# Two modulated layers with attention, pooling, convolution and indexed key selection

A Trainium2 kernel in raw Bass, and a series of changes to it. Each change is traced through the code, then its result is given.

The kernel carries a 256-token, 2048-wide sequence through two modulated layers, with activations held transposed in `X`. Weight slabs stream by DMA into four half-slab slots of `raw`, and slab 12 into `Y`; from slab 12 on the scalar and vector engines split them into high and low parts, and PE multiplies them into the PSUM banks. Beside this, the modulation is built in twelve pieces: SP loads units, the vector engine adds them into two `acc` slots that the pool engine clears, and PE reduces each piece. Layer 1 also scores keys for selection from `QI`, `KW` and `KI` through `logits`. Counting semaphores such as `pe_half`, `ada_done`, `mod_sum`, `z_free` and `acc_zero` order all five engines.

## The inputs

The reference program's inputs, by name, type and shape:

~~~text
x: float32 [1, 256, 2048]
c: float32 [1, 2048]
norm_g: float32 [2, 2048]
ada_w: float32 [2, 2048, 6144]
ada_b: float32 [2, 6144]
w_out: float32 [2, 2048, 2048]
ev_w_in: float32 [1, 2048, 6144]
pool_w: float32 [1, 4, 256, 256]
pool_scale: float32 [1, 1024]
moba_qn: float32 [1, 128]
moba_kn: float32 [1, 128]
od_w_in: float32 [1, 2048, 7752]
dsa_qn: float32 [1, 128]
dsa_kn: float32 [1, 128]
conv_w: float32 [1, 31, 1024]
conv_b: float32 [1, 1024]
conv_ln_g: float32 [1, 1024]
conv_ln_b: float32 [1, 1024]
~~~

## The kernel

This version passes the check below. Parts that the changes do not touch are left out, as marked.

~~~python
from contextlib import ExitStack
import concourse.bass as bass
from concourse import mybir
F32 = mybir.dt.float32
F32R = mybir.dt.float32r
ALU = mybir.AluOpType
ACT = mybir.ActivationFunctionType
AX_X = mybir.AxisListType.X
P = 128
D_MODEL = 2048
SEQ = 256
HALF = D_MODEL // 2
KC = D_MODEL // P
HC = HALF // P
QT = SEQ // P
EPS = 1e-6
BIG = 2.56e32
NEG_INF = -1e30
DSA_SEL = SEQ // 4
IDX_HEADS = 8
IDX_DIM = 64
CONV_WIDTH = 31
PAD = CONV_WIDTH - 1
KEYS = P + SEQ
U0, Q0, V0, G0, O0 = 0, 8, 24, 32, 48
AB1, QI1, KW1, Q1, V1, G1, O1 = 64, 80, 84, 85, 101, 109, 125
N_SLABS = 141
AHEAD = 2
K0, K1 = Q0 + 8, Q1 + 8
PIECE = 1024
UNITS = D_MODEL // P
GROUP = 4
FIRST = 4 * UNITS
PIECES = [("h", 0, 0), ("h", 0, 1), ("h", 0, 2), ("h", 0, 3), ("h", 1, 0), ("h", 1, 1), ("gate", 0, 0),
          ("gate", 0, 1), ("h", 1, 2), ("h", 1, 3), ("gate", 1, 0), ("gate", 1, 1)]
UNIT_RATES = ((10, 34, 2), (34, 45, 1), (45, 47, 2), (47, 48, 1), (48, 62, 2),
              (62, 70, 1), (70, 72, 2), (110, 111, 2), (112, 113, 2), (115, 117, 1), (121, 125, 1), (125, 132, 2))
H_PIECE = {0: (0, 1, 2, 3), 1: (4, 5, 8, 9)}
GATE = {0: 6, 1: 10}
WIDE = (12, 8)
UNSPLIT = WIDE[0]
C_C = 0
C_NORM = C_C + KC
C_ADAB = C_NORM + 2 * KC
C_PSC = C_ADAB + len(PIECES) * HC
C_QK = C_PSC + HC
C_CW = C_QK + 4
C_CB = C_CW + HC * CONV_WIDTH
C_LG = C_CB + HC
C_LB = C_LG + HC
N_PAR = C_LB + HC
def shift_col(layer, j):
    return HC * H_PIECE[layer][j // GROUP] + 4 * (j % GROUP // 2) + 2 + j % 2
# ... lines 54 to 71 left out
def build(nc, xT, params, pool_w, w_slabs, ada_units, x1_dram, outT):
    ctx = ExitStack()
    with ctx:
        def sb(name, shape, dt=F32):
            return ctx.enter_context(nc.sbuf_tensor(name, shape, dt))
        def sem(name):
            return ctx.enter_context(nc.semaphore(name))
# ... lines 79 to 87 left out
        X = sb("X", [P, KC, SEQ])
        V = sb("V", [P, QT, HALF])
        Y = sb("Y", [P, HC, SEQ])
        U = sb("U", [P, HC, PAD + SEQ])
        T = sb("T", [P, 2, SEQ])
        SG = sb("SG", [P, 2, SEQ])
        SP = sb("SP", [P, 2, KEYS])
        PTs = sb("PTs", [P, 2, KEYS])
        KD = sb("KD", [P, QT, P])
        D = sb("D", [P, KEYS])
        MK = sb("MK", [P, KEYS])
        DS = sb("DS", [P, 2, KEYS])
        ident = sb("ident", [P, P])
        ones = sb("ones", [P, P])
        QI = sb("QI", [P, IDX_HEADS // 2, SEQ])
        KW = sb("KW", [P, SEQ])
        KI = sb("KI", [P, SEQ])
# ... lines 105 to 121 left out
        psum = [ctx.enter_context(nc.psum_tensor(f"bank{i}", [P, 512], F32)) for i in range(8)]
        Z, S, PT, O, M, XB = psum[0:2], psum[2:4], psum[4], psum[5], psum[6], psum[7]
        squares = SP[:, 0, 0:SEQ]
        VX = V[:].rearrange("p a (b t) -> p (a b) t", t=SEQ)
        KT = X[:, HC:2 * HC, :].rearrange("p a t -> p (a t)").rearrange("p (q n) -> p q n", q=QT)
        PW = V[:].rearrange("p a (b c) -> p (a b) c", c=512).rearrange("p g (k n) -> p g k n", k=2)
# ... lines 128 to 137 left out
        ada_done = sem("ada_done")
        acc_zero = sem("acc_zero")
        mod_sum = sem("mod_sum")
        half_sum = sem("half_sum")
        mod_done = sem("mod_done")
        cexp = sem("cexp")
# ... lines 144 to 155 left out
        q_read = sem("q_read")
        s_read = sem("s_read")
        xr_done = sem("xr_done")
        h_done = sem("h_done")
        hhi_done = sem("hhi_done")
        hlo_done = sem("hlo_done")
        qk_stat = sem("qk_stat")
        tanh_done = sem("tanh_done")
        gated = sem("gated")
        ghi_done, glo_done = sem("ghi_done"), sem("glo_done")
        gain_ready = sem("gain_ready")
        xr_in = [sem(f"xr_in{i}") for i in range(4)]
        store = [sem(f"store{i}") for i in range(4)]
        last_store = sem("last_store")
        d_ready, pool_mm, pool_out = sem("d_ready"), sem("pool_mm"), sem("pool_out")
        kdiag, kb_done, kmul = sem("kdiag"), sem("kb_done"), sem("kmul")
        ds_ready, scored, s_added, max_done = sem("ds_ready"), sem("scored"), sem("s_added"), sem("max_done")
        exp_done, p_scaled, pt_done, pt_copied = sem("exp_done"), sem("p_scaled"), sem("pt_done"), sem("pt_copied")
        pv_done, o_copied = sem("pv_done"), sem("o_copied")
        u_done = sem("u_done")
        wt_done, wi_ready = sem("wt_done"), sem("wi_ready")
        ki_in, cm_ready = sem("ki_in"), sem("cm_ready")
        logit, relu, score, mask_ready = sem("logit"), sem("relu"), sem("score"), sem("mask_ready")
        conv_seq = sem("conv_seq")
        mean_mm, ln_sub, ln_sq, var_mm = sem("mean_mm"), sem("ln_sub"), sem("ln_sq"), sem("var_mm")
        ln_mul, ln_act, ln_out = sem("ln_mul"), sem("ln_act"), sem("ln_out")
        N_TAPS = HC * CONV_WIDTH
        block = ctx.enter_context(nc.Block())
        def run(eng, w0, w1, step):
            with eng.Fori(0, (w1 - w0) // 2) as t:
                step(w0, t)
                step(w0 + 1, t)
            if (w1 - w0) % 2:
                step(w1 - 1, None)
        def now(w, t):
            return w if t is None else w + 2 * t
        def unit_slot(n):
            return n % 8 if n < FIRST else n % 4
        def unit_uses(n, t):
            uses = n // 8 + 1 if n < FIRST else FIRST // 8 + (n - FIRST) // 4 + 1
            return uses if t is None else uses + t
        def unit_at(n):
            slot = unit_slot(n)
# ... lines 199 to 203 left out
        def half_slot(w, half):
            return (2 * w + half) % 4
        def half_uses(w, half, t):
            n = (2 * w + half) // 4 + 1
            return n if t is None else n + t
        def x_written(eng, layer, count):
            last = (O0, O1)[layer] + count - 1
            for w in (last - 1, last):
                eng.wait_ge(z_free[w % 2], w // 2 + 2)
        def wide(s):
            return (Z[0], Z[1], S[0], S[1], PT, XB)[s // 2][:, s % 2 * SEQ:(s % 2 + 1) * SEQ]
        def flat(ap):
            return ap.rearrange("p a t -> p (a t)")
        def bank_uses(w, t):
            return w // 2 if t is None else w // 2 + t
        def spare_half(half):
            return Y[:, 4 * half:4 * half + 4, :].rearrange("p a (b n) -> p (a b) n", n=P)
        def load_spare(eng):
            eng.wait_ge(ada_done, FIRST + 4)
            for half in range(2):
                eng.dma_start(spare_half(half), w_slabs[UNSPLIT:UNSPLIT + 1, :, 8 * half:8 * half + 8, :]
                              .rearrange("a p k n -> p (a k) n")).then_inc(y_in[half], 16)
        def load_slab(eng, w, t):
            for half in range(2):
                slot = half_slot(w, half)
                if w == UNSPLIT + 2:
                    eng.wait_ge(pe_half, 2 * (w - 2) + half + 1)
                    eng.sem_inc(raw_in[slot], 16)
                elif w > UNSPLIT:
                    eng.wait_ge(lo_done, 2 * now(w, t) + half + 1)
                    if w == UNSPLIT + 1:
                        eng.wait_ge(pe_half, 2 * w + half + 1)
                elif w >= 2:
                    eng.wait_ge(pe_half, 2 * w + half + 1)
                k0 = K0 if w < V0 else K1
                if k0 <= w < k0 + HC:
                    second = (w - k0) % 2
                    k = 8 * second + 4 * half
                    eng.dma_start(raw[:, slot].rearrange("p (a k) n -> p a (k n)", a=2),
                                  w_slabs[bass.ds(now(w - second, t), 2), :, k:k + 4, :]
                                  .rearrange("a p k n -> p a (k n)")).then_inc(raw_in[slot], 16)
                    continue
                eng.dma_start(raw[:, slot], w_slabs[bass.ds(now(w, t), 1), :, 8 * half:8 * half + 8, :]
                              .rearrange("a p k n -> p (a k) n")).then_inc(raw_in[slot], 16)
        @block.sync
        def _(sp):
# ... lines 250 to 252 left out
            def load_units(n, count, t):
                for u in range(count):
                    unit = n + u if t is None else n + u + 4 * t
                    if n >= FIRST:
                        sp.wait_ge(ada_done, unit + 1)
                    elif unit >= 8:
                        sp.wait_ge(ada_done, unit - 3)
                    sp.dma_start(unit_at(n + u), ada_units[bass.ds(unit, 1)].rearrange("a p n -> p (a n)"))\
                      .then_inc(ada_in[unit_slot(n + u)], 16)
            load_units(0, 6, None)
            sp.dma_start(X[:], xT).then_inc(x_in, 16)
            def load_halves(p):
                for n in range(UNITS):
                    unit, half, u = UNITS * p + n, n // 8, n % 8
                    sp.wait_ge(ada_done, unit - 3)
                    sp.dma_start(unit_at(unit).rearrange("p (a n) -> p a n", a=2),
                                 ada_units[UNITS * p + 2 * u:UNITS * p + 2 * u + 2, :,
                                           PIECE // 2 * half:PIECE // 2 * (half + 1)]
                                 .rearrange("a p n -> p a n")).then_inc(ada_in[unit_slot(unit)], 16)
            load_units(6, 2 * UNITS - 6, None)
            load_halves(2)
# ... lines 274 to 282 left out
            def step(w, t):
                load_slab(sp, w + AHEAD, t)
                load_units(*units_at(w), t)
# ... lines 286 to 299 left out
        def _(pool):
            n = [0]
            def own(ins):
                n[0] += 1
                ins.then_inc(pool_self, 1)
                pool.wait_ge(pool_self, n[0])
            pool.memset(acc[:, 0, :], 0.0).then_inc(acc_zero, 1)
            pool.memset(acc[:, 1, :], 0.0).then_inc(acc_zero, 1)
            pool.memset(tab[:], 1.0).then_inc(const, 1)
            pool.memset(ones[:], 1.0).then_inc(const, 1)
# ... lines 310 to 313 left out
            pool.iota(rc[:], pattern=[[1, 16]], base=1, channel_multiplier=0,
                      allow_small_or_imprecise_dtypes=True).then_inc(const, 1)
            for c0, c1, q0 in ((0, P, 0), (P, KEYS, P)):
                own(pool.iota(D[:, c0:c1], pattern=[[1, c1 - c0]], base=-q0, channel_multiplier=-1,
# ... lines 318 to 320 left out
            def clear(piece):
                pool.wait_ge(mod_sum, piece - 1)
                pool.memset(acc[:, piece % 2, :], 0.0).then_inc(acc_zero, 1)
            def slopes(layer, heads=range(HC)):
                mask = D if layer == 0 else MK
                for h in heads:
                    a = HC * layer + h
                    if a >= 2:
                        pool.wait_ge(s_added, a - 1)
                    pool.tensor_scalar(DS[:, a % 2, :], mask[:], 2.0 ** -(h + 1), None, ALU.mult)\
                        .then_inc(ds_ready, 1)
# ... lines 332 to 350 left out
            def store_x(layer, m):
                x_written(pool, layer, 4 * (m + 1))
                pool.dma_start((x1_dram if layer == 0 else outT)[:, 4 * m:4 * m + 4, :],
                               X[:, 4 * m:4 * m + 4, :]).then_inc(store[m], 16)
# ... lines 355 to 363 left out
            clear(7)
            slopes(0, range(2, HC))
            load_x(0, 2)
            load_x(0, 3)
            own(pool.memset(PTs[:, 0, :], 0.0))
            for c0, c1, q0 in ((0, P, 0), (P, KEYS, P)):
                pool.affine_select(out=PTs[:, 0, c0:c1], in_=PTs[:, 0, c0:c1], compare_op=ALU.is_ge,
                                   fill=NEG_INF, base=q0, pattern=[[-1, c1 - c0]],
                                   channel_multiplier=1).then_inc(cm_ready, 1)
            clear(8)
            pool.wait_ge(pt_done, HC)
            add_square(0)
            add_square(1)
            clear(9)
            for m in range(3):
                for j in range(4 * m + 2, 4 * m + 6):
                    add_square(j)
                store_x(0, m)
            clear(10)
            store_x(0, 3)
            clear(11)
            pool.wait_ge(z_free[KW1 % 2], KW1 // 2 + 2)
            pool.dma_start(KI[IDX_DIM:2 * IDX_DIM, :], KW[0:IDX_DIM, :]).then_inc(ki_in, 16)
            pool.wait_ge(mask_ready, 1)
            slopes(1)
            for m in range(4):
                pool.wait_ge(store[m], 16)
            load_x(1, 2)
            load_x(1, 3)
            load_x(1, 0)
            load_x(1, 1)
            for m in range(3):
                store_x(1, m)
            for m in range(3):
                pool.wait_ge(store[m], 32)
        @block.scalar
        def _(act):
            act.sem_inc(pe_half, 4)
            act.sem_inc(hi_done, 2 * UNSPLIT)
            n = [0]
            def own(ins):
                n[0] += 1
                ins.then_inc(act_seq, 1)
                act.wait_ge(act_seq, n[0])
            def hi(w, t, halves=(0, 1)):
                for half in halves:
                    slot = half_slot(w, half)
                    if w == UNSPLIT:
                        act.wait_ge(y_in[half], 16)
                        act.activation(whi[:, slot], spare_half(half), ACT.Copy).then_inc(hi_done, 1)
                        continue
                    act.wait_ge(raw_in[slot], 16 * half_uses(w, half, t))
                    if w >= UNSPLIT + 2:
                        act.wait_ge(pe_half, 2 * now(w, t) + half + 1)
                    act.activation(whi[:, slot], raw[:, slot], ACT.Copy).then_inc(hi_done, 1)
            def product(w, t):
                act.wait_ge(pe_half, 2 * now(w, t) + 2 + 4)
            def root(i, cols):
                act.wait_ge(var_ready, i + 1)
                act.activation(st[:, 1, 0:cols], st[:, 0, 0:cols], ACT.Sqrt).then_inc(root_done, 1)
            def square_x(i, j):
                if i >= 2:
                    act.wait_ge(stat_done, i - 1)
                act.activation(T[:, i % 2, :], X[:, j, :], ACT.Square).then_inc(sq_done, 1)
            def full_h(chunks):
                for j in chunks:
                    col = shift_col(0, j)
                    act.wait_ge(xr_done, j + 1)
                    act.activation(X[:, j, :], X[:, j, :], ACT.Identity, bias=mod[:, col:col + 1])\
                       .then_inc(h_done, 1)
                    act.wait_ge(h_done, j + 1)
                    act.activation(hhi[:, j, :], X[:, j, :], ACT.Copy).then_inc(hhi_done, 1)
# ... lines 436 to 441 left out
            def step_qk(w, t, q0, kind, layer):
                hi(w + AHEAD, t)
                evict_qk(w, t, q0, kind, layer)
# ... lines 445 to 478 left out
            def round_gated(w, t, g0, layer):
                c = now(w, t) - g0
                act.wait_ge(gated, KC * layer + c + 1)
                act.activation(ghi[:, bass.ds(c, 1), :].rearrange("p a t -> p (a t)"), SG[:, w % 2, :],
                               ACT.Copy).then_inc(ghi_done, 1)
            def step_g(w, t, g0, layer):
                hi(w + AHEAD, t)
                tanh_gate(w, t, g0, layer)
                round_gated(w - 1, t, g0, layer)
            def attend(layer, i):
# ... lines 489 to 499 left out
                if 0 <= i - 1 < HC:
                    a = HC * layer + i - 1
                    act.wait_ge(pt_done, a + 1)
                    if a >= 2:
                        act.wait_ge(pv_done, a - 1)
                    act.activation(PTs[:, a % 2, :], PT[:, 0:KEYS], ACT.Copy).then_inc(pt_copied, 1)
                if 0 <= i - 2 < HC:
                    a = HC * layer + i - 2
                    act.wait_ge(pv_done, a + 1)
                    act.activation(X[:, i - 2, :], O[:, 0:SEQ], ACT.Copy).then_inc(o_copied, 1)
                if 0 <= i < HC:
                    a = HC * layer + i
                    act.wait_ge(max_done, a + 1)
                    for q, (c0, c1) in enumerate(((0, P), (P, KEYS))):
                        e = act.activation(SP[:, a % 2, c0:c1], SP[:, a % 2, c0:c1], ACT.Exp,
                                           bias=nm[:, a % 2, q:q + 1], accum_out=ls[:, a % 2, q:q + 1])
                        e.then_inc(exp_done, 1)
# ... lines 517 to 521 left out
                                   scale=par[:, C_PSC + j:C_PSC + j + 1]).then_inc(pool_out, 1)
            def warm(func):
                act.activation(tab[:], tab[:], func)
            act.wait_ge(par_in, 16)
            act.activation(ctmp[:], par[:, C_C:C_C + KC], ACT.Exp, scale=-1.0).then_inc(cexp, 1)
            for l in range(2):
                own(act.activation(qgain[:, l:l + 1], par[:, C_QK + 2 * l:C_QK + 2 * l + 1], ACT.Copy,
                                   scale=float(P) ** -0.5))
            act.activation(lnh[:], par[:, C_LG:C_LG + 2 * HC], ACT.Copy, scale=0.5).then_inc(act_seq, 1)
            n[0] += 1
            act.wait_ge(const, 1)
            warm(ACT.Sqrt)
            act.wait_ge(x_in, 16)
            for j in range(KC):
                square_x(j, j)
            root(0, QT)
            act.wait_ge(ada_in[unit_slot(12)], 16 * unit_uses(12, None))
            load_slab(act, 0, None)
            load_slab(act, 1, None)
            act.wait_ge(spread, 1)
            act.activation(DS[:, 0, 0:SEQ], XB[:, 0:SEQ], ACT.Copy).then_inc(r_copied, 1)
            for c0, c1, slabs in ((0, 2, (2,)), (2, 4, (3, 4)), (4, 8, (5, 6)), (8, 10, (7,)), (10, 12, (8, 9))):
                full_h(range(c0, c1))
                for w in slabs:
                    load_slab(act, w, None)
            full_h(range(12, 14))
            full_h(range(14, 16))
            hi(12, None)
            act.wait_ge(pe_half, 2 * WIDE[0] + 4)
            act.wait_ge(hlo_done, KC)
            for s in range(8):
                read = act.activation(U[:, s, PAD:PAD + SEQ], wide(s), ACT.Copy)
                if s < 4:
                    read.then_inc(z_free[s // 2], 3)
                else:
                    read.then_inc(s_read, 1)
                if s == 1:
                    hi(13, None)
            for i in range(4):
                act.activation(X[:, i, :], wide(8 + i), ACT.Copy, scale=qgain[:, 0:1])
                act.activation((T, SG)[i // 2][:, i % 2, :], wide(8 + i), ACT.Square).then_inc(q_read, 1)
            hi(14, None)
            act.wait_ge(qk_stat, 4)
            evict_qk(12, None, Q0, "q", 0)
            step_qk(13, None, Q0, "q", 0)
            step_qk(14, None, Q0, "q", 0)
# ... lines 568 to 594 left out
            def step_o0(w, t):
                hi(w + AHEAD, t, (0,))
                square_new(w - O0 - 1, t)
                hi(w + AHEAD, t, (1,))
# ... lines 599 to 646 left out
            def step_qi(w, t):
                hi(w + AHEAD, t)
                product(w, t)
                act.activation(QI[:, bass.ds(now(w, t) - QI1, 1), :].rearrange("p a t -> p (a t)"),
                               Z[w % 2][:, 0:SEQ], ACT.Copy).then_inc(z_free[w % 2], 1)
            run(act, QI1, KW1, step_qi)
            hi(KW1 + AHEAD, None)
            product(KW1, None)
            act.activation(KW[:], Z[KW1 % 2][:, 0:SEQ], ACT.Copy).then_inc(z_free[KW1 % 2], 1)
            step_qk(85, None, Q1, "q", 1)
            for w in range(86, 94):
# ... lines 658 to 662 left out
                hh = w - 86
                act.wait_ge(logit, hh + 1)
                if hh >= 2:
                    act.wait_ge(score, 2 * (hh - 1))
                act.activation(SP[:, hh % 2, :], S[hh % 2][:, 0:KEYS], ACT.Relu,
                               scale=float(IDX_DIM) ** -0.5).then_inc(relu, 1)
            for w in range(94, V1):
                hi(w + AHEAD, None)
# ... lines 671 to 705 left out
        def _(pe):
# ... lines 707 to 709 left out
            def keep_warm(count, bank=PT):
                for _ in range(count):
                    mm(bank[:, 0:P], ones[:], ident[:], start=True, stop=True)
# ... lines 713 to 778 left out
            def slab_h(w, t):
                slab(w, t, hhi, hlo)
            def slab_g(w, t):
                slab(w, t, ghi, glo)
            def by_token(bank, chunk, first, last):
                for q in range(QT):
                    ins = mm(bank[:, q:q + 1], chunk[:, q * P:(q + 1) * P], ones[:, 0:1],
                             start=(first and q == 0), stop=last, skip_group_check=True)
                return ins
            def x_stat(i, runtime=None):
                pe.wait_ge(sq_done, (i if runtime is None else runtime) + 1)
                by_token(M, T[:, i % 2, :], i % KC == 0, i % KC == KC - 1).then_inc(stat_done, 1)
            def spread_token(i):
                pe.wait_ge(diag_ready, i + 1)
                for q in range(QT):
                    ins = mm(XB[:, q * P:(q + 1) * P], ones[:], KD[:, q, :], start=True, stop=True)
                ins.then_inc(spread, 1)
            def reduce_part(p, j, half=False):
                if j == 0 and not half:
                    pe.wait_ge(ada_done, UNITS * (p + 1) + 4)
                    if p >= 1:
                        pe.wait_ge(mod_done, p)
# ... lines 801 to 806 left out
            def reduce_piece(p):
                for j in range(HC):
                    reduce_part(p, j)
            def with_piece(p):
                return lambda c: c < HC and reduce_part(p, c)
# ... lines 812 to 817 left out
            def pool_product(g):
# ... lines 819 to 827 left out
                ins.then_inc(pool_mm, 1)
            def slab_v(w, v0, keys=False):
                pair, second = (w - v0) // 2, (w - v0) % 2
                b = (v0 + pair) % 2
# ... lines 832 to 853 left out
            def attend(layer, v0, w):
# ... lines 855 to 863 left out
                if 0 <= i < HC:
# ... lines 865 to 868 left out
                    if a >= 2:
                        pe.wait_ge(s_added, a - 1)
                    keys = KT[:, :, i * P:(i + 1) * P]
                    mm(S[a % 2][:, 0:P], X[:, i, 0:P], keys[:, 0, :], start=True, stop=True)
                    mm(S[a % 2][:, P:KEYS].rearrange("p (a n) -> p a n", a=2), X[:, i, P:SEQ], keys,
                       start=True, stop=True)\
                        .then_inc(scored, 1)
                if 0 <= i - 1 < HC:
# ... lines 877 to 880 left out
                    else:
                        pe.wait_ge(pool_out, HC)
                    for keys in range(0, KEYS, P):
                        ins = nc.tensor.transpose(PT[:, keys:keys + P], SP[:, a % 2, keys:keys + P], ident[:])
                    ins.then_inc(pt_done, 1)
                if 0 <= i - 2 < HC:
                    a, h = HC * layer + i - 2, i - 2
                    pe.wait_ge(pt_copied, a + 1)
                    b = (v0 + h // 2) % 2
                    pe.wait_ge(z_free[b], (v0 + 1 - b) // 2 + 1 + 2 * (h // 4 + 1))
                    pe.wait_ge(mod_done, 6 if layer == 0 else 10)
                    if a:
                        pe.wait_ge(o_copied, a)
                    mm(O[:, 0:SEQ], V[:, 0, h * P:(h + 1) * P], PTs[:, a % 2, 0:SEQ], start=True, stop=False)
                    mm(O[:, P:SEQ], V[:, 1, h * P:(h + 1) * P], PTs[:, a % 2, SEQ:KEYS],
                       start=False, stop=True).then_inc(pv_done, 1)
            def logits(hh):
                c, p0 = hh // 2, IDX_DIM * (hh % 2)
                keys = KW if p0 == 0 else KI
                if hh == 0:
                    pe.wait_ge(z_free[KW1 % 2], KW1 // 2 + 2)
                    pe.wait_ge(s_read, 8)
                if hh == 1:
                    pe.wait_ge(ki_in, 16)
                if hh >= 2:
                    pe.wait_ge(relu, hh - 1)
                mm(S[hh % 2][:, 0:P], QI[p0:p0 + IDX_DIM, c, 0:P], keys[p0:p0 + IDX_DIM, 0:P],
                   start=True, stop=True)
                mm(S[hh % 2][:, P:KEYS], QI[p0:p0 + IDX_DIM, c, P:SEQ], keys[p0:p0 + IDX_DIM, :],
                   start=True, stop=True).then_inc(logit, 1)
            pe.wait_ge(const, 3)
            for i in range(KC):
                x_stat(i)
            halved = (2, 3)
            def reduce_half(p, half):
                pe.wait_ge(ada_done, UNITS * p + 8 * (half + 1) + 4)
                if not half:
                    pe.wait_ge(mod_done, p)
                for j in range(4 * half, 4 * half + 4):
                    ins = reduce_part(p, j, half=True)
                if not half:
                    ins.then_inc(half_sum, 1)
            for c in range(12):
                p = c // GROUP
                if c % GROUP == 0 and p not in halved:
                    reduce_piece(p)
                    if p == 0:
                        spread_token(0)
                    keep_warm(6, M)
                if c % GROUP == GROUP - 1 and p + 1 in halved:
                    reduce_half(p + 1, 0)
                if c % GROUP == 1 and p in halved:
                    reduce_half(p, 1)
                unsplit_chunk(c)
            unsplit_chunk(12)
            unsplit_chunk(13)
            pe.wait_ge(ada_done, UNITS * 4 + 4)
            for j in range(4, HC):
                reduce_part(3, j)
# ... lines 940 to 942 left out
            def slab_stat(q0):
                def step(w, t):
                    slab_h(w, t)
                    qk_stats(w - 1, t, q0)
                return step
# ... lines 948 to 1005 left out
            for q in range(QT):
                ins = nc.tensor.transpose(XB[:, q * P:(q + 1) * P], KW[:, q * P:(q + 1) * P], ident[:])
            ins.then_inc(wt_done, 1)
            for w in range(86, K1):
                slab_stat(Q1)(w, None)
# ... lines 1011 to 1042 left out
        def _(dve):
            n = [0]
            def seq(ins):
                n[0] += 1
                ins.then_inc(dve_seq, 1)
            def settle():
                dve.wait_ge(dve_seq, n[0])
            def lo(w, t, halves=(0, 1)):
                for half in halves:
                    s = half_slot(w, half)
                    dve.wait_ge(hi_done, 2 * now(w, t) + half + 1)
                    source = spare_half(half) if w == UNSPLIT else raw[:, s]
                    dve.tensor_tensor(wlo[:, s], source, whi[:, s].bitcast(F32), ALU.subtract)\
                        .then_inc(lo_done, 1)
            def add_units(first, count, t):
                for u in range(count):
                    unit = first + u if t is None else first + u + 4 * t
                    p = first // UNITS
                    k = unit - UNITS * p
                    dve.wait_ge(ada_in[unit_slot(first + u)], 16 * unit_uses(first + u, t))
                    dve.wait_ge(ada_done, unit + 4)
                    dve.scalar_tensor_tensor(acc[:, p % 2, :], unit_at(first + u), cact[:, bass.ds(k, 1)],
                                             acc[:, p % 2, :], ALU.mult, ALU.add).then_inc(ada_done, 1)
            def units(w, t):
                first, count = units_at(w)
                if count:
                    if t is None and first % UNITS == 0:
                        dve.wait_ge(acc_zero, first // UNITS + 1)
                    add_units(first, count, t)
            def half_units(first, count):
                for unit in range(first, first + count):
                    u, p, half = unit % UNITS, unit // UNITS, PIECE // 2
                    out = acc[:, p % 2, PIECE // 2 * (u // 8):PIECE // 2 * (u // 8 + 1)]
                    k = 2 * (u % 8)
                    dve.wait_ge(ada_in[unit_slot(unit)], 16 * unit_uses(unit, None))
                    dve.wait_ge(ada_done, unit + 4)
                    seq(dve.scalar_tensor_tensor(out, unit_at(unit)[:, 0:half], cact[:, k:k + 1], out,
                                                 ALU.mult, ALU.add))
                    settle()
                    dve.scalar_tensor_tensor(out, unit_at(unit)[:, half:], cact[:, k + 1:k + 2], out,
                                             ALU.mult, ALU.add).then_inc(ada_done, 1)
            def keep_cols(p, c0, c1):
                return dve.tensor_tensor(mod[:, p * HC + c0:p * HC + c1], O[:, c0:c1],
                                         par[:, C_ADAB + p * HC + c0:C_ADAB + p * HC + c1], ALU.add)
            def keep_piece(p, first=0):
                dve.wait_ge(mod_sum, p + 1)
                keep_cols(p, first, HC).then_inc(mod_done, 1)
            def gain_cols(layer, g, h0, h1):
                p, j = H_PIECE[layer][g], GROUP * g + 2 * h0
                col = C_NORM + KC * layer + j
                scales = mod[:, p * HC + 4 * h0:p * HC + 4 * h1].rearrange("p (h c) -> p h c", c=4)[:, :, 0:2]
                out, gain = (a.rearrange("p (h c) -> p h c", c=2) for a in (
                    hgain[:, j:j + 2 * (h1 - h0)], par[:, col:col + 2 * (h1 - h0)]))
                return dve.scalar_tensor_tensor(out, scales, 1.0, gain, ALU.add, ALU.mult)
            def make_gain(layer, g, h0=0):
                dve.wait_ge(mod_done, H_PIECE[layer][g] + 1)
                gain_cols(layer, g, h0, 2).then_inc(gain_ready, 1)
            def rsqrt(i, cols, src, count, keys=None):
                a, s, r, y = (st[:, k, 0:cols] for k in (0, 1, 2, 3))
                if keys is not None:
                    parts = a.rearrange("p (q n) -> p q n", q=QT)
                    seq(dve.tensor_scalar(parts[:, :, HC:KC], keys, 1.0 / count, EPS, ALU.mult, ALU.add))
                    a, src = parts[:, :, 0:HC], src.rearrange("p (q n) -> p q n", q=QT)[:, :, 0:HC]
                    settle()
                dve.tensor_scalar(a, src, 1.0 / count, EPS, ALU.mult, ALU.add).then_inc(var_ready, 1)
                a = st[:, 0, 0:cols]
                dve.wait_ge(root_done, i + 1)
                seq(dve.reciprocal(r, s))
                settle()
                seq(dve.tensor_tensor(y, r, r, ALU.mult))
                settle()
                seq(dve.scalar_tensor_tensor(st[:, 4, 0:cols], y, -0.5, a, ALU.mult, ALU.mult))
                settle()
                seq(dve.scalar_tensor_tensor(rr[:, 0:cols], st[:, 4, 0:cols], 1.5, r, ALU.add, ALU.mult))
                settle()
            def token_diag():
                for q in range(QT):
                    ins = dve.tensor_scalar(KD[:, q, :], ident[:], rr[:, q:q + 1], None, ALU.mult)
                ins.then_inc(diag_ready, 1)
            def norm_x(layer, j):
                if layer or j not in (8, 9, 12, 13):
                    dve.wait_ge(gain_ready, 4 * layer + j // GROUP + 1)
                if layer and j % 4 == 0:
                    dve.wait_ge(store[j // 4], 16)
                factors = (DS[:, 0, 0:SEQ], XB[:, 0:SEQ])[layer]
                dve.scalar_tensor_tensor(X[:, j, :], X[:, j, :], hgain[:, j:j + 1], factors,
                                         ALU.mult, ALU.mult).then_inc(xr_done, 1)
            def lower_h(layer, j):
                col = shift_col(layer, j)
                dve.wait_ge(xr_done, KC * layer + j + 1)
                dve.wait_ge(hhi_done, KC * layer + j + 1)
                if layer == 0:
                    dve.tensor_tensor(hlo[:, j, :], X[:, j, :], hhi[:, j, :].bitcast(F32), ALU.subtract)\
                       .then_inc(hlo_done, 1)
                    return
                dve.scalar_tensor_tensor(hlo[:, j, :], X[:, j, :], mod[:, col:col + 1],
                                         hhi[:, j, :].bitcast(F32), ALU.add, ALU.subtract).then_inc(hlo_done, 1)
            def make_h(layer, chunks, lead=2):
                for i in range(len(chunks) + lead):
                    if i < len(chunks):
                        norm_x(layer, chunks[i])
                    if i >= lead:
                        lower_h(layer, chunks[i - lead])
# ... lines 1146 to 1205 left out
            def attend(layer, i):
# ... lines 1207 to 1227 left out
                if 0 <= i < HC:
                    settle()
                    dve.wait_ge(s_added, a0(layer, i) + 1)
                    for q, (c0, c1) in enumerate(((0, P), (P, KEYS))):
# ... lines 1232 to 1235 left out
                        else:
                            seq(ins)
            def a0(layer, i):
                return HC * layer + i
            def divide(layer, i):
                if 0 <= i < HC:
                    a = HC * layer + i
                    dve.wait_ge(exp_done, 2 * (a + 1))
                    seq(dve.reciprocal(rl[:, i % 2, :], ls[:, i % 2, :]))
                    settle()
                    for q, (c0, c1) in enumerate(((0, P), (P, KEYS))):
                        ins = dve.tensor_scalar(SP[:, i % 2, c0:c1], SP[:, i % 2, c0:c1], rl[:, i % 2, q:q + 1],
                                                None, ALU.mult)
                        ins.then_inc(p_scaled, 1)
# ... lines 1250 to 1252 left out
                for j, k in plan.get(w, ()):
                    wcol = C_CW + j * CONV_WIDTH + k
                    if k == 0:
                        dve.wait_ge(u_done, max(4, j + 1))
                        ins = dve.tensor_scalar(Y[:, j, :], U[:, j, 0:SEQ], par[:, wcol:wcol + 1],
                                                par[:, C_CB + j:C_CB + j + 1], ALU.mult, ALU.add)
                    else:
                        dve.wait_ge(conv_seq, taps[0] - 1)
                        ins = dve.scalar_tensor_tensor(Y[:, j, :], U[:, j, k:k + SEQ], par[:, wcol:wcol + 1],
                                                       Y[:, j, :], ALU.mult, ALU.add)
                    ins.then_inc(conv_seq, 1)
                    taps[0] += 1
            dve.wait_ge(cexp, 1)
            seq(dve.tensor_scalar(ctmp[:], ctmp[:], 1.0, None, ALU.add))
            settle()
            seq(dve.reciprocal(ctmp[:], ctmp[:]))
            settle()
            seq(dve.tensor_tensor(cact[:], ctmp[:], par[:, C_C:C_C + KC], ALU.mult))
            dve.wait_ge(const, 5)
            seq(dve.reciprocal(rc[:], rc[:]))
            settle()
            def first_half(p):
                dve.wait_ge(half_sum, (2, 3).index(p) + 1)
                seq(keep_cols(p, 0, 4))
                settle()
                seq(gain_cols(0, p, 0, 1))
                settle()
                norm_x(0, GROUP * p)
                norm_x(0, GROUP * p + 1)
            def second_half(p):
                keep_piece(p, first=4)
                make_gain(0, p, h0=1)
                norm_x(0, GROUP * p + 2)
                norm_x(0, GROUP * p + 3)
            def whole(p):
                keep_piece(p)
                make_gain(0, p)
                for j in range(GROUP * p, GROUP * (p + 1)):
                    norm_x(0, j)
            dve.wait_ge(acc_zero, 1)
            add_units(0, 16, None)
            dve.wait_ge(stat_done, KC)
            rsqrt(0, QT, M[:, 0:QT], D_MODEL)
            token_diag()
            dve.wait_ge(acc_zero, 2)
            add_units(UNITS, 1, None)
            dve.wait_ge(r_copied, 1)
            whole(0)
            add_units(UNITS + 1, 15, None)
            dve.wait_ge(acc_zero, 3)
            half_units(2 * UNITS, 1)
            whole(1)
            half_units(2 * UNITS + 1, 7)
            half_units(2 * UNITS + 8, 1)
            first_half(2)
            half_units(2 * UNITS + 9, 7)
            dve.wait_ge(acc_zero, 4)
            half_units(48, 1)
            second_half(2)
            half_units(49, 7)
            half_units(56, 1)
            for j in range(6):
                lower_h(0, j)
            first_half(3)
            half_units(57, 7)
            second_half(3)
            for j in range(6, 14):
                lower_h(0, j)
            lower_h(0, 14)
            lower_h(0, 15)
            def plain(w, t):
                lo(w + AHEAD, t, (0,))
                units(w, t)
                lo(w + AHEAD, t, (1,))
            plain(10, None)
            plain(11, None)
            plain(12, None)
            dve.wait_ge(z_free[0], WIDE[0] // 2 + 1)
            pool_branch(0)
            plain(13, None)
            dve.wait_ge(z_free[1], WIDE[0] // 2 + 1)
            pool_branch(1)
            run(dve, 14, 16, plain)
            plain(16, None)
            dve.wait_ge(s_read, 4)
            pool_branch(2)
            plain(17, None)
            pool_branch(3)
            dve.wait_ge(acc_zero, 6)
            run(dve, 18, 20, plain)
            run(dve, 20, 22, plain)
            keep_piece(4)
            run(dve, 22, V0, plain)
            def attention_step(w, v0, g0, layer, more=None):
# ... lines 1347 to 1366 left out
            def step_g(g0, layer):
                def step(w, t):
                    plain(w, t)
                    split_gated(w - 1, t, g0, layer)
                    gate(w, t, g0, layer)
                return step
# ... lines 1373 to 1457 left out
            for w in range(AB1 + WIDE[1], 117):
# ... lines 1459 to 1483 left out
                if w == 85:
                    dve.wait_ge(wt_done, 1)
                    seq(dve.tensor_scalar(wi[:], XB[:, 0:SEQ].rearrange("p (a b) -> p a b", a=QT)
                                          [:, :, IDX_DIM:IDX_DIM + IDX_HEADS],
                                          float(IDX_HEADS) ** -0.5, None, ALU.mult))
                    settle()
                if 86 <= w < 94:
                    hh = w - 86
                    dve.wait_ge(relu, hh + 1)
                    if hh == 0:
                        dve.wait_ge(cm_ready, 2)
                    else:
                        dve.wait_ge(score, 2 * hh)
                    for q, (c0, c1) in enumerate(((0, P), (P, KEYS))):
                        dve.scalar_tensor_tensor(PTs[:, 0, c0:c1], SP[:, hh % 2, c0:c1], wi[:, q, hh:hh + 1],
                                                 PTs[:, 0, c0:c1], ALU.mult, ALU.add).then_inc(score, 1)
                if 94 <= w < 98:
                    if w == 94:
# ... lines 1502 to 1538 left out
def kernel(**inputs):
    import numpy as np
    import concourse.bacc as bacc
    from concourse.bass_utils import run_bass_kernel_spmd
    def slabs(w):
        k, n = w.shape
        return w.reshape(k // P, P, n // P, P).transpose(2, 1, 0, 3)
    def cols(v):
        return v.reshape(-1, P).T
# ... lines 1548 to 1559 left out
    def by_token(v):
        return v.reshape(HC // 2, 2, P, KC, P).transpose(0, 2, 3, 1, 4).reshape(HC // 2, P, 2, KC, P)\
            .transpose(0, 2, 1, 3, 4).reshape(HC, P, KC, P)
    def wide(first):
        return first.transpose(2, 0, 1, 3).reshape(len(first), KC, P, P).transpose(0, 2, 1, 3)
    w_slabs = np.concatenate([wide(w_slabs[:WIDE[0]]), w_slabs[WIDE[0]:V0], by_token(w_slabs[V0:G0]), w_slabs[G0:AB1],
# ... lines 1566 to 1574 left out
    def two_rows(units):
        return units.reshape(UNITS // 2, 2, P, 2, PIECE // 2).transpose(3, 0, 2, 1, 4).reshape(UNITS, P, PIECE)
# ... lines 1577 to 1594 left out
    args = [nc.dram_tensor(name, a.shape, F32, kind="ExternalInput").ap() for name, a in arrays.items()]
    args.append(nc.dram_tensor("x1_dram", (P, KC, SEQ), F32, kind="Internal").ap())
    args.append(nc.dram_tensor("outT", (P, KC, SEQ), F32, kind="ExternalOutput").ap())
# ... lines 1598 to 1602 left out
~~~

## The check

Each version is built for the chip and then run in the instruction-level simulator with its race detector on. The run must end, and the outputs must be finite and agree with the reference within bounds. A version can fail by a data race (a PSUM bank conflict among them), a semaphore race, a deadlock, NaN or inf, wrong values, a read of memory that it has not written, or a refusal by the build. The simulator fills memory that was never written with NaN and refuses most reads of bytes that still belong to an earlier tile.

## Change 1, to the kernel above

~~~diff
--- before.py
+++ after.py
@@ -174,6 +174,7 @@
         pv_done, o_copied = sem("pv_done"), sem("o_copied")
         u_done = sem("u_done")
         wt_done, wi_ready = sem("wt_done"), sem("wi_ready")
+        key_pad = sem("key_pad")
         ki_in, cm_ready = sem("ki_in"), sem("cm_ready")
         logit, relu, score, mask_ready = sem("logit"), sem("relu"), sem("score"), sem("mask_ready")
         conv_seq = sem("conv_seq")
@@ -382,8 +383,12 @@
             clear(10)
             store_x(0, 3)
             clear(11)
+            pool.wait_ge(acc_zero, len(PIECES))
+            pool.memset(KI[0:IDX_DIM, :], 0.0).then_inc(key_pad, 1)
             pool.wait_ge(z_free[KW1 % 2], KW1 // 2 + 2)
             pool.dma_start(KI[IDX_DIM:2 * IDX_DIM, :], KW[0:IDX_DIM, :]).then_inc(ki_in, 16)
+            pool.wait_ge(wt_done, 1)
+            pool.memset(KW[IDX_DIM:2 * IDX_DIM, :], 0.0).then_inc(key_pad, 1)
             pool.wait_ge(mask_ready, 1)
             slopes(1)
             for m in range(4):
@@ -900,14 +905,13 @@
                 if hh == 0:
                     pe.wait_ge(z_free[KW1 % 2], KW1 // 2 + 2)
                     pe.wait_ge(s_read, 8)
+                    pe.wait_ge(key_pad, 2)
                 if hh == 1:
                     pe.wait_ge(ki_in, 16)
                 if hh >= 2:
                     pe.wait_ge(relu, hh - 1)
-                mm(S[hh % 2][:, 0:P], QI[p0:p0 + IDX_DIM, c, 0:P], keys[p0:p0 + IDX_DIM, 0:P],
-                   start=True, stop=True)
-                mm(S[hh % 2][:, P:KEYS], QI[p0:p0 + IDX_DIM, c, P:SEQ], keys[p0:p0 + IDX_DIM, :],
-                   start=True, stop=True).then_inc(logit, 1)
+                mm(S[hh % 2][:, 0:P], QI[:, c, 0:P], keys[:, 0:P], start=True, stop=True)
+                mm(S[hh % 2][:, P:KEYS], QI[:, c, P:SEQ], keys[:], start=True, stop=True).then_inc(logit, 1)
             pe.wait_ge(const, 3)
             for i in range(KC):
                 x_stat(i)
~~~

The change has the pool engine zero `KI[0:IDX_DIM]` and `KW[IDX_DIM:2 * IDX_DIM]`, signalling `key_pad`, and makes `logits` contract over all 128 partitions. Two things are to be checked: whether every reader of the upper rows of `KW` has finished before the `memset` of them, and whether the two pool increments of `key_pad` are ordered as its waiters and the race detector require.

PE transposes both halves of `KW` into `XB` and puts `wt_done` on the last transpose, ahead of its slabs from 86 on, where head `w - 86` begins. The Trainium skill (TensorE: Matmul & The Clock Gate) states that matmuls complete in program order, so `pool.wait_ge(wt_done, 1)` covers both reads. The vector engine takes `wi` from `XB`, and the DMA into `KI` reads `KW[0:IDX_DIM, :]` only. No reader of the old rows 64–127 of `KW` is left when they are zeroed.

`key_pad` receives one increment from the `KI` fill and one from the `KW` fill. Its only waiter is `pe.wait_ge(key_pad, 2)`; two is the total, so either completion order serves. The fills cover partitions 0–63 and 64–127 and share none. `clear(11)` covers all 128, and `pool.wait_ge(acc_zero, len(PIECES))` sees it finished first. `slopes(1)`, also on all 128, waits for `mask_ready`, which comes after the scores of every head and so after PE's wait for both fills.

Each matmul now meets keys over zeros in `KW`, or zeros over keys in `KI`, so the other head's 64 rows of `QI` add zero.

Verdict: it passes the check.

Result: the version passed the check.

## Change 2, on top of change 1

~~~diff
--- before.py
+++ after.py
@@ -388,7 +388,9 @@
             pool.wait_ge(z_free[KW1 % 2], KW1 // 2 + 2)
             pool.dma_start(KI[IDX_DIM:2 * IDX_DIM, :], KW[0:IDX_DIM, :]).then_inc(ki_in, 16)
             pool.wait_ge(wt_done, 1)
+            pool.wait_ge(key_pad, 1)
             pool.memset(KW[IDX_DIM:2 * IDX_DIM, :], 0.0).then_inc(key_pad, 1)
+            pool.wait_ge(key_pad, 2)
             pool.wait_ge(mask_ready, 1)
             slopes(1)
             for m in range(4):
@@ -910,8 +912,10 @@
                     pe.wait_ge(ki_in, 16)
                 if hh >= 2:
                     pe.wait_ge(relu, hh - 1)
-                mm(S[hh % 2][:, 0:P], QI[:, c, 0:P], keys[:, 0:P], start=True, stop=True)
-                mm(S[hh % 2][:, P:KEYS], QI[:, c, P:SEQ], keys[:], start=True, stop=True).then_inc(logit, 1)
+                mm(S[hh % 2][:, 0:P], QI[p0:p0 + IDX_DIM, c, 0:P], keys[p0:p0 + IDX_DIM, 0:P],
+                   start=True, stop=True)
+                mm(S[hh % 2][:, P:KEYS], QI[p0:p0 + IDX_DIM, c, P:SEQ], keys[p0:p0 + IDX_DIM, :],
+                   start=True, stop=True).then_inc(logit, 1)
             pe.wait_ge(const, 3)
             for i in range(KC):
                 x_stat(i)
~~~

The change returns the matmuls of `logits` to `IDX_DIM` partitions per head, keeps both zero fills, and puts pool waits on `key_pad` before and after the second one. Two things are to be checked: whether each pool wait on `key_pad` is met by increments already issued, and whether the rows of `QI`, `KW` and `KI` from `p0` on are complete when each head reads them.

`pool.memset(KI[0:IDX_DIM, :], 0.0)` carries the first `key_pad` increment and stands ahead of `pool.wait_ge(key_pad, 1)`. The `KW` fill carries the second and stands directly ahead of `pool.wait_ge(key_pad, 2)`. The counts 1 and 2 equal the increments issued by then. The `KW` fill also needs `wt_done`, which PE gives before its slabs from 86 on, where the heads start. Neither wait closes a circle.

Even heads read rows 0–63 of `QI` and `KW`; odd heads read rows 64–127 of `QI` and `KI`. The scalar engine writes `QI` at slabs 80–83 and `KW` at slab 84, in one FIFO queue. The `KW` copy brings `z_free[0]` to 84 // 2 + 2 = 44, the count PE waits for at head 0. The upper rows of `KI` come from the DMA, and head 1 waits for its full `ki_in` of 16. Later heads follow both waits.

The zeroed rows, `KI[0:IDX_DIM]` and `KW[IDX_DIM:2 * IDX_DIM]`, are read by no matmul of `logits`.

Verdict: it passes the check.

Result: the version passed the check.

## Change 3, on top of change 1

~~~diff
--- before.py
+++ after.py
@@ -383,7 +383,6 @@
             clear(10)
             store_x(0, 3)
             clear(11)
-            pool.wait_ge(acc_zero, len(PIECES))
             pool.memset(KI[0:IDX_DIM, :], 0.0).then_inc(key_pad, 1)
             pool.wait_ge(z_free[KW1 % 2], KW1 // 2 + 2)
             pool.dma_start(KI[IDX_DIM:2 * IDX_DIM, :], KW[0:IDX_DIM, :]).then_inc(ki_in, 16)
~~~

The change removes the pool engine's wait for `acc_zero` to reach `len(PIECES)` ahead of the `memset` of `KI[0:IDX_DIM, :]`. Two things are to be checked: whether that `memset` is safe while the `memset` of `clear(11)` may still be running, and whether the two `memset` increments of `key_pad` stay ordered as the race detector requires.

`clear(11)` writes `acc[:, 1, :]` on all 128 partitions; the `KI` fill writes other bytes on partitions 0–63. Q7 cores 0–3 serve those partitions in both, and each core takes its instructions in order, so the `KI` fill is safe. `key_pad` gets two increments, and its only waiter, PE, asks for 2, so their order does not matter.

The `KW` fill is the third place. It starts at partition 64, and the cores are counted from an instruction's first partition, so core 0 writes 64–79. In `clear(11)` core 4 writes those partitions. The Trainium skill (GPSIMD Engine Reference) states that consecutive Pool instructions are no barrier between cores.

The waits in between are `z_free[0]` at 44, from the scalar engine, and `wt_done`, from PE ahead of slab 86. The vector engine asks for `acc_zero` 12 only at unit 176, and `UNIT_RATES` has reached 64 + 104 = 168 units by slab 110. Nothing tells the pool engine that `clear(11)` is done, so two cores may write partitions 64–79 at once.

Verdict: it fails with a data race.

Result: the version failed with a data race.

~~~text
RaceCondition: Serialization hazard (Pool instruction with Q7 core 4 writing SBUF partitions 64-79 then Pool instruction with Q7 core 0 writing SBUF partitions 64-79): the earlier instruction is Pool instruction #61 and engine Pool is only synchronized with Pool instructions through #59 when the current instruction issues; two Q7 cores both reading, or both writing, the same 16 SBUF partitions at the same time can corrupt data and hang the Pool engine (seen on trn2 hardware). Make the Pool engine wait for the earlier instruction's completion before it issues the current one.
Earlier instruction:
I-1160 :  PL Memset wait:S[mod_sum]>=10 out=[dt.float32@acc_set+1024:[[2048, 128], [1, 1024]]] mode=Const constant=0  update:S[acc_zero]++1
Current instruction:
[cut]
~~~

## Change 4, on top of change 1

~~~diff
--- before.py
+++ after.py
@@ -383,12 +383,13 @@
             clear(10)
             store_x(0, 3)
             clear(11)
-            pool.wait_ge(acc_zero, len(PIECES))
             pool.memset(KI[0:IDX_DIM, :], 0.0).then_inc(key_pad, 1)
             pool.wait_ge(z_free[KW1 % 2], KW1 // 2 + 2)
             pool.dma_start(KI[IDX_DIM:2 * IDX_DIM, :], KW[0:IDX_DIM, :]).then_inc(ki_in, 16)
             pool.wait_ge(wt_done, 1)
+            pool.wait_ge(key_pad, 1)
             pool.memset(KW[IDX_DIM:2 * IDX_DIM, :], 0.0).then_inc(key_pad, 1)
+            pool.wait_ge(key_pad, 2)
             pool.wait_ge(mask_ready, 1)
             slopes(1)
             for m in range(4):
~~~

The change removes the pool engine's wait on `acc_zero` before the `KI` `memset` and adds pool waits on `key_pad` before and after the `KW` `memset`. Two things are to be checked: whether the `KI` `memset` needs no ordering after `clear(11)`, and whether the two increments of `key_pad` are ordered for every wait on it.

`clear(11)` zeroes `acc[:, 1, :]` on 128 partitions, and the next fill zeroes `KI[0:IDX_DIM, :]` on partitions 0–63. The bytes differ. Q7 cores 0–3 write partitions 0–63 in both, and each core works in order, so no two cores meet on the same 16 partitions. The `KI` fill needs no wait.

Until the `KW` fill is issued, only the `KI` fill can bring `key_pad` to 1, so `pool.wait_ge(key_pad, 1)` is that fill's completion. The Trainium skill (GPSIMD Engine Reference) states that a Pool instruction completes only when all eight cores are done, idle ones answering too. Each core has then passed its share of `clear(11)`. This orders the `KW` fill, whose partitions 64–79 belong to core 0 but belonged to core 4 in `clear(11)`.

`key_pad` at 2 needs the `KW` fill's own increment. PE's wait for 2 thus means both fills, and the pool engine reaches `slopes(1)`, which writes `DS` on 128 partitions, only after that count.

Verdict: it passes the check.

Result: the version passed the check.

## Change 5, on top of change 4

~~~diff
--- before.py
+++ after.py
@@ -383,6 +383,7 @@
             clear(10)
             store_x(0, 3)
             clear(11)
+            pool.wait_ge(acc_zero, len(PIECES))
             pool.memset(KI[0:IDX_DIM, :], 0.0).then_inc(key_pad, 1)
             pool.wait_ge(z_free[KW1 % 2], KW1 // 2 + 2)
             pool.dma_start(KI[IDX_DIM:2 * IDX_DIM, :], KW[0:IDX_DIM, :]).then_inc(ki_in, 16)
@@ -1276,55 +1277,48 @@
             dve.wait_ge(const, 5)
             seq(dve.reciprocal(rc[:], rc[:]))
             settle()
-            def first_half(p):
-                dve.wait_ge(half_sum, (2, 3).index(p) + 1)
-                seq(keep_cols(p, 0, 4))
+            def group_of_h(g, unit):
+                j = GROUP * g
+                keep_piece(g)
+                make_gain(0, g)
+                norm_x(0, j)
+                norm_x(0, j + 1)
+                unit(0)
+                lower_h(0, j)
+                norm_x(0, j + 2)
+                unit(1)
+                lower_h(0, j + 1)
+                norm_x(0, j + 3)
+                unit(2)
+                lower_h(0, j + 2)
+                unit(3)
+                lower_h(0, j + 3)
+            def first_half():
+                dve.wait_ge(half_sum, 1)
+                seq(keep_cols(3, 0, 4))
                 settle()
-                seq(gain_cols(0, p, 0, 1))
+                seq(gain_cols(0, 3, 0, 1))
                 settle()
-                norm_x(0, GROUP * p)
-                norm_x(0, GROUP * p + 1)
-            def second_half(p):
-                keep_piece(p, first=4)
-                make_gain(0, p, h0=1)
-                norm_x(0, GROUP * p + 2)
-                norm_x(0, GROUP * p + 3)
-            def whole(p):
-                keep_piece(p)
-                make_gain(0, p)
-                for j in range(GROUP * p, GROUP * (p + 1)):
-                    norm_x(0, j)
+                make_h(0, range(12, 14))
             dve.wait_ge(acc_zero, 1)
             add_units(0, 16, None)
             dve.wait_ge(stat_done, KC)
             rsqrt(0, QT, M[:, 0:QT], D_MODEL)
             token_diag()
-            dve.wait_ge(acc_zero, 2)
-            add_units(UNITS, 1, None)
             dve.wait_ge(r_copied, 1)
-            whole(0)
-            add_units(UNITS + 1, 15, None)
-            dve.wait_ge(acc_zero, 3)
-            half_units(2 * UNITS, 1)
-            whole(1)
-            half_units(2 * UNITS + 1, 7)
-            half_units(2 * UNITS + 8, 1)
-            first_half(2)
-            half_units(2 * UNITS + 9, 7)
+            for p in (1, 2):
+                dve.wait_ge(acc_zero, p + 1)
+                group_of_h(p - 1, lambda i: add_units(UNITS * p + i, 1, None))
+                add_units(UNITS * p + 4, 12, None)
             dve.wait_ge(acc_zero, 4)
-            half_units(48, 1)
-            second_half(2)
-            half_units(49, 7)
-            half_units(56, 1)
-            for j in range(6):
-                lower_h(0, j)
-            first_half(3)
-            half_units(57, 7)
-            second_half(3)
-            for j in range(6, 14):
-                lower_h(0, j)
-            lower_h(0, 14)
-            lower_h(0, 15)
+            group_of_h(2, lambda i: half_units(48 + i, 1))
+            half_units(52, 4)
+            half_units(56, 2)
+            first_half()
+            half_units(58, 6)
+            keep_piece(3, first=4)
+            make_gain(0, 3, h0=1)
+            make_h(0, range(14, 16))
             def plain(w, t):
                 lo(w + AHEAD, t, (0,))
                 units(w, t)
~~~

The change restores the pool wait on `acc_zero` and rewrites the vector engine's layer-0 schedule, with whole-piece handling for piece 2 and a split only for piece 3. Two things are to be checked: whether PE can signal `mod_sum` for piece 2 without first needing a chunk that `group_of_h(2)` makes, and whether `half_sum` at 1 means that piece 3's first half is summed.

`group_of_h(2, ...)` opens with `keep_piece(2)`, which waits for `mod_sum` 3. PE still has `halved = (2, 3)` and finishes piece 2 by `reduce_half(2, 1)` at `c == 9`, behind `unsplit_chunk(8)`. Chunk 8 is normalised only after that `keep_piece(2)`, so the two wait for each other. `half_sum` rises first in `reduce_half(2, 0)`, so a count of 1 stands for piece 2, not piece 3. Both places are faulty.

PE meets another fault first, at `c == 7`, before `c == 9` and before the vector engine reaches `first_half()`. `reduce_half(2, 0)` waits for `ada_done` 16 * 2 + 8 + 4 = 44, which with the offset of 4 means units 0–39, and for `mod_done` 2. It then reads the first columns of `acc[:, 0, :]`.

In the version it starts from, `half_units` had completed columns 0–511 by unit 39. Now `add_units(UNITS * p + 4, 12, None)` adds units 36–47, each writing all 1024 columns. Units 40–47 write what PE is reading, and no wait separates them: a data race on `acc`.

Verdict: it fails with a data race.

Result: the version failed with a data race.

~~~text
RaceCondition: Single-core race (core 0)
READ(acc) without proper synchronization with prior op WRITE(acc) which is DVE instruction #73, but this READ is only synchronized with DVE instructions through #71.
Prior Instruction I-8674 : DVE TensorScalarPtr wait:S[ada_done]>=45 out=[dt.float32@acc_set:[[2048, 128], [1, 1024]]] in=[dt.float32@ada_set+1024:[[4096, 128], [1, 1024]], dt.float32@cact_set+9:[[16, 128], [1, 1]], dt.float32@acc_set:[[2048, 128], [1, 1024]]] op0=AluOpType.mult reverse0=False op1=AluOpType.add reverse1=False apply_transpose=False is_tensor_scalar_addr=False is_scalar_tensor_tensor=True is_tensor_tensor_scan=False negate_second_output=False  update:S[ada_done]++1
[cut]
~~~
